# A change to a kernel

A Trainium2 kernel in Tile for eight cores. Each change is traced through the code before it is run; then its result is given, and at the end why.

## The inputs

From the reference program:

~~~python
D_MODEL = 1024
BATCH = 1
SEQ = 512
DEPTH = 2
CHUNK = 64
N_MIXERS = 2
MLSTM_HEADS = 4
MLSTM_DK = 128
MLSTM_DV = 256
CONV_W = 4
POOL_WINDOWS = (2, 4, 8, 16)
POOL_GROUPS = 4
POOL_GW = D_MODEL // POOL_GROUPS
MEM_LEN = 256
XATTN_HEADS = 4
XATTN_HD = D_MODEL // XATTN_HEADS
D_FF = 4 * D_MODEL
N_A = (DEPTH + 1) // 2
N_B = DEPTH // 2
ALPHA = (2 * DEPTH) ** 0.25
BETA = (8 * DEPTH) ** -0.25
LN_EPS = 1e-5
kernel_name = "hybrid_mlstm_pool_memxattn_trunk"
_drawn_inputs = setup_float32
def setup_float32(seed: int = 0) -> dict:
    key = jax.random.key(0)
    ks = jax.random.split(key, 20)
    H = MLSTM_HEADS
    nqk, nv = 2 * H * MLSTM_DK, H * MLSTM_DV
    p_in = nqk + nv + D_MODEL + 2 * H
    nrm = jax.random.normal
    f_bias = jnp.linspace(3.0, 6.0, H, dtype=jnp.float32)
    gate_b = jnp.concatenate([0.1 * nrm(ks[3], (N_A, H)),
                              f_bias[None, :] + 0.1 * nrm(ks[4], (N_A, H))], axis=-1)
    return {
        "x": nrm(ks[0], (BATCH, SEQ, D_MODEL), jnp.float32),
        "mem": nrm(ks[1], (BATCH, MEM_LEN, D_MODEL), jnp.float32),
        "mlstm_w_in": nrm(ks[2], (N_A, D_MODEL, p_in), jnp.float32) * D_MODEL ** -0.5,
        "mlstm_gate_b": gate_b,
        "mlstm_conv_w": nrm(ks[5], (N_A, CONV_W, nqk), jnp.float32) * CONV_W ** -0.5,
        "mlstm_norm_g": 1.0 + 0.02 * nrm(ks[6], (N_A, nv), jnp.float32),
        "mlstm_w_out": nrm(ks[7], (N_A, nv, D_MODEL), jnp.float32) * (nv ** -0.5) * BETA,
        "pool_w": nrm(ks[8], (N_B, POOL_GROUPS, POOL_GW, POOL_GW), jnp.float32) * (POOL_GW ** -0.5) * BETA,
        "pool_scale": 1.0 + 0.02 * nrm(ks[9], (N_B, D_MODEL), jnp.float32),
        "mem_w_kv": nrm(ks[10], (D_MODEL, 2 * D_MODEL), jnp.float32) * D_MODEL ** -0.5,
        "xattn_wq": nrm(ks[11], (DEPTH, D_MODEL, D_MODEL), jnp.float32) * D_MODEL ** -0.5,
        "xattn_wo": nrm(ks[12], (DEPTH, D_MODEL, D_MODEL), jnp.float32) * (D_MODEL ** -0.5) * BETA,
        "mlp_w1": nrm(ks[13], (DEPTH, D_MODEL, D_FF), jnp.float32) * D_MODEL ** -0.5,
        "mlp_b1": 0.01 * nrm(ks[14], (DEPTH, D_FF), jnp.float32),
        "mlp_w2": nrm(ks[15], (DEPTH, D_FF, D_MODEL), jnp.float32) * (D_FF ** -0.5) * BETA,
        "mlp_b2": 0.01 * nrm(ks[16], (DEPTH, D_MODEL), jnp.float32),
        "ln_g": 1.0 + 0.02 * nrm(ks[17], (DEPTH, 3, D_MODEL), jnp.float32),
        "ln_b": 0.02 * nrm(ks[18], (DEPTH, 3, D_MODEL), jnp.float32),
    }
def setup_float32(seed=0):
    import zlib
    import numpy as np
    out = dict(_drawn_inputs(seed))
    spreads = {}
    factors = {'mlstm_norm_g': 26.603, 'pool_scale': 25.277, 'mlp_b1': 8.0, 'mlp_b2': 6.289}
    for name, (base, spread) in spreads.items():
        noise = np.random.default_rng([zlib.crc32(name.encode()), seed]).standard_normal(out[name].shape)
        drawn = base * np.exp(spread * noise) if base else spread * noise
        out[name] = __import__('jax').numpy.asarray(drawn.astype(out[name].dtype))
    for name, factor in factors.items():
        out[name] = (out[name] * factor).astype(out[name].dtype)
    return out
def setup_inputs():
    return {k: jnp.asarray(v).astype(jnp.bfloat16) for k, v in setup_float32(0).items()}
~~~

## The kernel

This version passes the check below. Parts that the changes do not touch are left out, as marked.

~~~python
import numpy as np
import ml_dtypes
import concourse.bass as bass
from concourse import mybir
from concourse.libnrt import PhysicalAddress, get_dma_mask_from_physical, logical_to_physical_core_id
BF = mybir.dt.bfloat16
F32 = mybir.dt.float32
AF = mybir.ActivationFunctionType
OP = mybir.AluOpType
AX = mybir.AxisListType
GROUPS = [list(range(8))]
ALPHA = 4.0 ** 0.25
EPS = 1e-5
MESH = ("core_a", "core_b", "hbm")
def input_shard_spec():
    return {
        "mlp_w1": (None, None, MESH),
        "mlp_b1": (None, MESH),
        "mlp_w2": (None, MESH, None),
    }
def _tables():
    b = np.zeros((8, 80, 4, 64), np.float32)
    t = np.arange(64)
    for pid in range(8):
        for g in range(4):
            w = 2 ** (g + 1)
            cnt = np.minimum(64 * pid + t + 1, w).astype(np.float32)
            for s in range(80):
                d = s - 16
                inside = (d <= t) & (d > t - w) & (64 * pid + d >= 0)
                b[pid, s, g, :] = inside / cnt - (d == t)
    sel = np.zeros((8, 80, 64), np.float32)
    sel[:, 16 + t, t] = 1.0
    return np.concatenate([b.reshape(8 * 80, 256), sel.reshape(8 * 80, 64)], axis=1).astype(ml_dtypes.bfloat16)
def kernel(tc, ins, outs):
    nc = tc.nc
    out = outs[0]
    V, S, T, P, Y = nc.vector, nc.scalar, nc.tensor, nc.gpsimd, nc.sync
# ... lines 39 to 42 left out
    eye = np.eye(128, dtype=np.float32)
    idal_d = nc.inline_tensor(np.concatenate([eye, eye * np.float32(al_hi), eye * np.float32(al_lo)], axis=1).astype(ml_dtypes.bfloat16), name="c_idal")
    band_d = nc.inline_tensor(_tables(), name="c_band")
    pid = Y.partition_id()
    head = pid // 2
    mhalf = pid % 2
    SYNC = mybir.DependencyInfo(mybir.DependencyClass.Sync, mybir.DependencyReason.DATA)
    ET = mybir.EngineType
    with tc.sbuf_pool(name="keep", bufs=1) as kp, tc.psum_pool(name="psum", bufs=8) as pp, tc.manual_schedule(engines={ET.PE, ET.Activation, ET.DVE, ET.Pool}):
        cnt = [0]
        def uniq(n):
            cnt[0] += 1
            return f"{n}_{cnt[0]}"
        def psum(shape, dt=F32):
            return pp.tile(shape, dt, name=uniq("ps"), tag="ps", bufs=7)
        def sb(shape, dt, n, tag=None):
            return kp.tile(shape, dt, name=uniq(n), tag=tag or n, bufs=1)
        chain = []
        def bulk(out, in_, depth=3):
            d = Y.dma_start(out=out, in_=in_)
            if len(chain) >= depth:
                tc.add_manual_dep(d.ins, chain[-depth].ins.name, SYNC, reason="bulk loads in turn")
            chain.append(d)
            return d
        LOCAL = P.remote_dma_broadcast_local_sem_inc
        class Sends:
            def __init__(self, cc, slot):
                self.cc, self.slot, self.srcs = cc, cc.sems[slot], []
            def send(self, slot, dst, src, acquire, **how):
                inc = self.cc.remote_dma_broadcast_einops(dst, src, remote_sem=self.cc.sems[slot], local_sem=self.slot, **how)
                self.cc.wait_inc(self.cc.sems[slot], inc, acquire=[acquire])
                self.srcs.append(src)
            def done(self):
                self.cc.wait_inc(self.slot, LOCAL * len(self.srcs), acquire_for_writing=self.srcs, block_collective=True)
        S.preload_act_table_set("softplus")
        ident = sb([128, 128], BF, "ident")
        idal = sb([128, 2, 128], BF, "idal")
        tri = sb([128, 128], F32, "tri")
        ones_b = sb([128, 128], BF, "ones_b")
        ones_m = sb([128, 128], BF, "ones_m")
        one_r = sb([1, 128], BF, "one_r")
        one_f = sb([1, 1], F32, "one_f")
        lnb_c = sb([128, 1], F32, "lnb_c")
        eps_c = sb([128, 1], F32, "eps_c")
        wrm = sb([128, 512], BF, "wrm")
# ... lines 88 to 91 left out
        V.memset(vr[:], 0.0)
        V.memset(one_f[:], 1.0)
        V.memset(one_r[:], 1.0)
        V.memset(lnb_c[:], float(np.log(EPS / 2)))
        V.memset(ones_b[:], 1.0)
        V.memset(eps_c[:], EPS)
        V.memset(ones_m[:], 1.0 / 1024)
        P.memset(zero[:], 0.0)
        def warm(n, cols=512):
            pw_ = pp.tile([128, 512], F32, name=uniq("pwarm"), tag="pwarm", bufs=1)
            for _ in range(n):
                T.matmul(pw_[:, 0:cols], wrm[:, 0:128], wrm[:, 0:cols], start=True, stop=True)
        x_sb = sb([128, 4, 1024], BF, "x_sb")
        xf = ins["x"][0]
        Y.dma_start(out=ident[:], in_=idal_d[:, 0:128])
        S.dma_start(out=x_sb[:, 0, :], in_=xf[0:128, :])
        S.dma_start(out=x_sb[:, 1, :], in_=xf[128:256, :])
        S.dma_start(out=x_sb[:, 2:4, :], in_=xf[256:512, :].rearrange("(r p) f -> p r f", p=128))
        wv_ = ins["mlstm_w_in"][0].rearrange("(k p) n -> p k n", p=128)
        wg = sb([128, 8, 2], BF, "wg")
        cwb = sb([4, 2, 128], BF, "cwb")
        wk_s, wq_s, wv_s, wo_s = (sb([128, 8, 128], BF, n) for n in ("wk_s", "wq_s", "wv_s", "wo_s"))
        for g in range(2):
            Y.dma_start(out=wg[:, :, g:g + 1], in_=wv_[:, :, bass.ds(head + (3072 + 4 * g), 1)])
        Y.dma_start(out=cwb[:], in_=ins["mlstm_conv_w"][0].rearrange("j (a n) -> j a n", a=2)[:, :, bass.ds(head * 128, 128)])
        Y.dma_start(out=gb[:], in_=ins["mlstm_gate_b"].rearrange("o (g h) -> o g h", g=2)[:, :, bass.ds(head, 1)].partition_broadcast(128).rearrange("p o g h -> p (o g h)"))
        Y.dma_start(out=wk_s[:], in_=wv_[:, :, bass.ds(head * 128 + 512, 128)])
        Y.dma_start(out=wq_s[:], in_=wv_[:, :, bass.ds(head * 128, 128)])
        Y.dma_start(out=wv_s[:], in_=wv_[:, :, bass.ds(pid * 128 + 1024, 128)])
        Y.dma_start(out=idal[:].rearrange("p a b -> p (a b)"), in_=idal_d[:, 128:384])
        Y.dma_start(out=tri[:], in_=tri_d[:, :])
        lng, lnb = ins["ln_g"], ins["ln_b"]
        Y.dma_start(out=vr[0:48, :], in_=lng.rearrange("l j (c f) -> (l j c) f", f=128))
        Y.dma_start(out=vr[48:96, :], in_=lnb.rearrange("l j (c f) -> (l j c) f", f=128))
        Y.dma_start(out=vr[96:104, :], in_=ins["mlp_b1"].rearrange("l (c f) -> (l c) f", f=128))
        Y.dma_start(out=vr[104:105, :], in_=ins["mlstm_norm_g"][:, bass.ds(pid * 128, 128)])
        Y.dma_start(out=vr[105:121, :], in_=ins["mlp_b2"].rearrange("l (c f) -> (l c) f", f=128))
        chain.append(Y.dma_start(out=wo_s[:], in_=wv_[:, :, bass.ds(pid * 128 + 2048, 128)]))
        mem_sb = sb([128, 1024], BF, "mem_sb")
        bulk(mem_sb[:], ins["mem"][0][bass.ds(mhalf * 128, 128), :])
        wkv = ins["mem_w_kv"].rearrange("(k p) n -> p k n", p=128)
        wkh, wvh = sb([128, 8, 256], BF, "wkh"), sb([128, 8, 256], BF, "wvh")
        wqh, woh = [], []
        def load_qo(l):
            wqh.append(sb([128, 8, 256], BF, f"wqh{l}", "wqh"))
            woh.append(sb([128, 2, 1024], BF, f"woh{l}", "woh"))
            bulk(wqh[l][:], ins["xattn_wq"][l].rearrange("(k p) n -> p k n", p=128)[:, :, bass.ds(head * 256, 256)])
            return lambda: bulk(woh[l][:], ins["xattn_wo"][l][bass.ds(head * 256, 256), :].rearrange("(k p) n -> p k n", p=128))
        wout = sb([128, 8, 1024], BF, "wout")
        wov = ins["mlstm_w_out"][0].rearrange("(k p) n -> p k n", p=128)
        bulk(wkh[:], wkv[:, :, bass.ds(head * 256, 256)])
        then = load_qo(0)
        for c in range(4):
            bulk(wout[:, 2 * c:2 * c + 2, :], wov[:, 2 * c:2 * c + 2, :])
        bulk(wvh[:], wkv[:, :, bass.ds(head * 256 + 1024, 256)])
        then()
        rowp = sb([1, 2048], BF, "rowp")
        b1r, lbr = rowp[:, 0:1024].rearrange("p (l f) -> p l f", l=2), rowp[:, 1024:2048]
        al_r = sb([1, 2, 64], BF, "al_r")
        for i_, a_ in enumerate((al_hi, al_lo)):
            P.memset(al_r[:, i_, :], float(a_))
        w1, w2 = [], []
        def load_w1(l, half):
            if half == 0:
                w1.append(sb([128, 8, 512], BF, f"w1{l}", "w10" if l == 0 else "x_sb"))
            v1 = ins["mlp_w1"][l].rearrange("(k p) n -> p k n", p=128)
            bulk(w1[l][:, 4 * half:4 * half + 4, :], v1[:, 4 * half:4 * half + 4, :])
        def load_w2(l):
            w2.append(sb([128, 4, 1024], BF, f"w2{l}", "w20" if l == 0 else "xT"))
            v2 = ins["mlp_w2"][l].rearrange("(k p) n -> p k n", p=128)
            for c in range(2):
                bulk(w2[l][:, 2 * c:2 * c + 2, :], v2[:, 2 * c:2 * c + 2, :])
        warm(12)
        xT = sb([128, 8, 512], BF, "xT")
        def x_tr(r):
            for hf in range(2):
                pt = psum([128, 4, 128], BF)
                for k in range(4):
                    T.transpose(pt[:, k, :], x_sb[:, r, (hf * 4 + k) * 128:(hf * 4 + k + 1) * 128], ident[:])
                if hf == 0:
                    V.tensor_copy(xT[:, 0:4, r * 128:(r + 1) * 128], pt[:])
                else:
                    S.copy(xT[:, 4:8, r * 128:(r + 1) * 128], pt[:])
        x_tr(0)
        WG = sb([128, 8, 2, 64], BF, "WG")
        V.tensor_copy(WG[:], wg[:].unsqueeze(3).to_broadcast([128, 8, 2, 64]))
        x_tr(1)
        x_tr(2)
        pcw = psum([128, 8], BF)
        for a_ in range(2):
            T.transpose(pcw[:, a_ * 4:a_ * 4 + 4], cwb[:, a_, :], ident[0:4, 0:4])
        cwT = sb([128, 8], F32, "cwT")
        V.tensor_scalar(cwT[:], pcw[:], 1.0, None, OP.mult)
        x_tr(3)
        diag = sb([128, 8, 128], BF, "diag")
        for j in (4, 5, 6, 7, 0, 1, 2, 3):
            P.tensor_scalar(diag[:, j, :], ident[:], cwT[:, j:j + 1], None, OP.mult)
        psg = psum([128, 512])
        for k in range(8):
            T.matmul(psg[:], WG[:, k, :, :].rearrange("p a b -> p (a b)"), xT[:, k, :], start=(k == 0), stop=(k == 7))
        gbf = sb([128, 2], F32, "gbf")
        V.tensor_copy(gbf[:], gb[:])
        ngf = sb([128, 1], F32, "ngf")
        V.tensor_scalar(ngf[:], gb[:, 1:2], -1.0, None, OP.mult)
        f1 = lambda n, tag=None: sb([128, 512], F32, n, tag)
        l1, F, a, M = f1("l1"), f1("F"), f1("a"), f1("M")
        S.activation(l1[0:64, :], psg[64:128, :], AF.Softplus, bias=ngf[64:128, :], scale=-1.0)
        S.preload_act_table_set("exp_and_others")
        pus = []
        for ws in (wk_s, wq_s):
            pu = psum([128, 512])
            for k in range(8):
                T.matmul(pu[:], ws[:, k, :], xT[:, k, :], start=(k == 0), stop=(k == 7))
            pus.append(pu)
        us = []
        for qi in range(2):
            u = sb([128, 515], BF, f"u{qi}")
            P.memset(u[:, 0:3], 0.0)
            S.copy(u[:, 3:515], pus[qi][:])
            us.append(u)
        V.tensor_tensor_scan(F[0:64, :], l1[0:64, :], zero[0:64, :], 0.0, OP.add, OP.add)
        V.scalar_tensor_tensor(a[0:64, :], psg[0:64, :], gbf[0:64, 0:1], F[0:64, :], OP.add, OP.add)
        V.tensor_tensor_scan(M[0:64, :], a[0:64, :], a[0:64, :], 0.0, OP.max, OP.max)
        V.tensor_copy(M[64:128, :], M[0:64, :])
        Md = sb([128, 4, 128], F32, "Md")
        V.tensor_tensor(out=Md[:], in0=M[:].rearrange("p (j f) -> p j f", j=4),
                        in1=tri[:].unsqueeze(1).to_broadcast([128, 4, 128]), op=OP.add)
        mm = f1("mm")
        P.tensor_tensor(out=mm[0:64, :], in0=F[0:64, :], in1=M[0:64, :], op=OP.subtract)
        P.tensor_copy(mm[64:128, :], mm[0:64, :])
        qkT = []
        off = [0, 512, 896, 1152]
        W = sb([128, 1280], F32, "W")
        asc = sb([128, 4], F32, "asc")
        def w_exp(j):
            S.activation(W[:, off[j]:off[j] + 128], Md[:, j, :], AF.Exp, scale=-1.0, bias=asc[:, j:j + 1])
            if j < 3:
                S.activation(W[:, off[j] + 128:off[j] + 512 - 128 * j], M[:, (j + 1) * 128:], AF.Exp, scale=-1.0, bias=asc[:, j:j + 1])
        pcs, es = [], []
        for qi, cj in enumerate((4, 0)):
            pc = psum([128, 512])
            for j in range(4):
                T.matmul(pc[:], diag[:, cj + j, :], us[qi][:, j:j + 512], start=(j == 0), stop=(j == 3))
            pcs.append(pc)
        psa = psum([128, 4])
        for j in range(4):
            T.matmul(psa[:, j:j + 1], a[0:1, j * 128:(j + 1) * 128], one_f[:], start=True, stop=True)
        V.tensor_copy(asc[:], psa[:])
        for qi in range(2):
            e = f1(f"e_{qi}")
            S.activation(e[:], pcs[qi][:], AF.Tanh, scale=0.5)
            o_ = sb([128, 512], BF, f"qk{qi}")
            V.scalar_tensor_tensor(o_[:], e[:], 1.0, pcs[qi][:], OP.add, OP.mult)
            qkT.append(o_)
        w_exp(0)
        pvv = psum([128, 4, 128])
        for t in range(4):
            for k in range(8):
                T.matmul(pvv[:, t, :], xT[:, k, t * 128:(t + 1) * 128], wv_s[:, k, :], start=(k == 0), stop=(k == 7))
        kT, qT_ = qkT
        v_sb = sb([128, 4, 128], BF, "v_sb")
        for j in range(1, 4):
            w_exp(j)
        sc = sb([128, 1280], BF, "sc")
        pSs = []
        for j in range(4):
            n = 512 - 128 * j
            pS = psum([128, 512])
            T.matmul(pS[:, 0:n], kT[:, j * 128:(j + 1) * 128], qT_[:, j * 128:], start=True, stop=True)
            pSs.append(pS)
        pso_ = psum([128, 512])
        for k in range(8):
            T.matmul(pso_[:], wo_s[:, k, :], xT[:, k, :], start=(k == 0), stop=(k == 7))
        for j in range(4):
            n = 512 - 128 * j
            V.scalar_tensor_tensor(sc[:, off[j]:off[j] + n], pSs[j][:, 0:n], 0.25 * 128 ** -0.5, W[:, off[j]:off[j] + n], OP.mult, OP.mult)
            if j == 0:
                S.copy(v_sb[:], pvv[:])
        eo = f1("eo", "l1")
        S.activation(eo[:], pso_[:], AF.Tanh, scale=0.5)
        em2 = f1("em2", "a")
        S.activation(em2[:], mm[:], AF.Exp, scale=2.0, bias=lnb_c[:])
        pv = psum([128, 128], BF)
        T.transpose(pv[:], vr[:], ident[:])
        vec = sb([128, 121], F32, "vec")
        V.tensor_copy(vec[:], pv[:, 0:121])
        V.tensor_scalar(vec[:, 105:121], vec[:, 105:121], 0.125, None, OP.mult)
        gb2 = sb([128, 48, 2], BF, "gb2")
        V.tensor_scalar(gb2[:, :, 0], vec[:, 0:48], -1.0, None, OP.mult)
        V.tensor_copy(gb2[:, :, 1], vec[:, 48:96])
        hng = sb([128, 1], F32, "hng")
        V.tensor_scalar(hng[:], vec[:, 104:105], 0.5, None, OP.mult)
        sog = f1("sog", "e_0")
        V.tensor_scalar(sog[:], eo[:], 1.0, hng[:], OP.add, OP.mult)
        pnum, pden = psum([128, 512]), psum([128, 512])
        for j in range(4):
            n = 512 - 128 * j
            T.matmul(pnum[:, j * 128:], v_sb[:, j, :], sc[:, off[j]:off[j] + n], start=(j == 0), stop=(j == 3))
        for j in range(4):
            n = 512 - 128 * j
            T.matmul(pden[:, j * 128:], ones_b[:], sc[:, off[j]:off[j] + n], start=(j == 0), stop=(j == 3))
        hsq = sb([128, 512], BF, "hsq")
        S.activation(hsq[:], pnum[:], AF.Square)
        ysend = sb([128, 8, 128], BF, "ysend")
        V.tensor_tensor(out=ysend[:, :, 0:64], in0=pnum[:].rearrange("p (s f) -> p s f", s=8), in1=sog[:].rearrange("p (s f) -> p s f", s=8), op=OP.mult)
        da = f1("da", "e_1")
        S.activation(da[:], pden[:], AF.Square, scale=float(np.sqrt(EPS / 2)))
        V.tensor_tensor(out=da[:], in0=da[:], in1=em2[:], op=OP.max)
        pssq = psum([128, 512])
        T.matmul(pssq[:], ones_b[:], hsq[:], start=True, stop=True)
        ysent = V.scalar_tensor_tensor(ysend[:, :, 64:128], pssq[:].rearrange("p (s f) -> p s f", s=8), 1.0 / 256, da[:].rearrange("p (s f) -> p s f", s=8), OP.mult, OP.add)
        S.preload_act_table_set("natural_log_exp_and_others")
        x0 = sb([128, 8, 64], BF, "x0")
        Y.dma_start(out=x0[:], in_=xT[:, :, bass.ds(pid * 64, 64)])
        chain.extend([ysent] * 3)
        load_w1(0, 0)
        yr = sb([128, 8, 128], BF, "yr")
        memT = sb([128, 8, 128], BF, "memT")
        KT, VT = sb([128, 2, 128], BF, "KT"), sb([128, 2, 128], BF, "VT")
        ev_eng, last_evac = [0], [None]
        def evac(dst, src, scale=None, on=None):
            ev_eng[0] ^= 1
            if on is V or (on is None and ev_eng[0]):
                if scale is None:
                    d = V.tensor_copy(dst, src)
                else:
                    d = V.tensor_scalar(dst, src, scale, None, OP.mult)
            elif scale is None:
                d = S.copy(dst, src)
            else:
                d = S.activation(dst, src, AF.Copy, scale=scale)
            last_evac[0] = d
        def mem_t():
            for hf in range(2):
                pt = psum([128, 4, 128], BF)
                for k in range(4):
                    T.transpose(pt[:, k, :], mem_sb[:, (hf * 4 + k) * 128:(hf * 4 + k + 1) * 128], ident[:])
                evac(memT[:, hf * 4:hf * 4 + 4, :], pt[:], on=(V, S)[hf])
        def mem_kv(dst, w, on):
            pk = psum([128, 2, 128])
            for dt in range(2):
                for k in range(8):
                    T.matmul(pk[:, dt, :], w[:, k, dt * 128:(dt + 1) * 128], memT[:, k, :], start=(k == 0), stop=(k == 7))
            evac(dst[:], pk[:], on=on)
# ... lines 336 to 339 left out
            def tr(hf):
                for dt in range(2):
                    pt = psum([128, 4, 128], BF)
                    for k in range(4):
                        T.transpose(pt[:, k, :], wqh[l][:, hf * 4 + k, dt * 128:(dt + 1) * 128], ident[:])
                    evac(wqT[l][:, dt, hf * 512:(hf + 1) * 512], pt[:].rearrange("p a b -> p (a b)"), on=(V, S)[dt])
# ... lines 346 to 354 left out
        def g_mm(l, sd_, k0, mid=None):
            Gm = sb([128, 9, 128], BF, f"Gm{l}", "Gm")
            for lo, hi in ((0, 4), (4, 8), (8, 9)):
                pg = psum([128, hi - lo, 128])
                for k in range(lo, hi):
                    for dt in range(2):
                        T.matmul(pg[:, k - lo, :], wqT[l][:, dt, k * 128:(k + 1) * 128], KT[:, dt, :], start=(dt == 0), stop=(dt == 1))
                if lo == 4 and mid:
                    mid()
                evac(Gm[:, lo:hi, :], pg[:], 1.0 / 16, on=V if lo == 4 else S)
                if lo == 0:
                    send_gh(sd_, k0, Gs[l][0], Gm[:, 0:4, :].rearrange("p a b -> p (a b)"))
            return lambda: send_gh(sd_, k0 + 1, Gs[l][1], Gm[:, 4:9, :].rearrange("p a b -> p (a b)"))
        def h_mm(l):
            Hm = sb([128, 2, 512], BF, f"Hm{l}", "Hm")
            for n in range(2):
                ph = psum([128, 512])
                for dt in range(2):
                    T.matmul(ph[:], VT[:, dt, :], woh[l][:, dt, n * 512:(n + 1) * 512], start=(dt == 0), stop=(dt == 1))
                evac(Hm[:, n, :], ph[:], on=(S, V)[n])
            return Hm
        def send_gh(sd_, slot, dst, mine):
            sd_.send(slot, dst[:], mine, dst[:], repeat="R p f -> S p R f")
        Gs, Hs = [], []
        def gh_tiles(l):
            Gs.append([sb([128, 8, 512], BF, f"Ga{l}", "Ga"), sb([128, 8, 640], BF, f"Gb{l}", "Gb")])
            Hs.append([sb([128, 8, 512], BF, f"H{n}_{l}", f"H{n}") for n in range(2)])
        gh_tiles(0)
        with tc.collective(replica_groups=GROUPS, shared_outs=[yr[:]] + [t[:] for t in Gs[0] + Hs[0]], sems=6) as cc:
            first = Sends(cc, 5)
            first.send(0, yr[:], ysend[:], yr[:], rearrange="R P S F -> S P R F")
            mem_t()
            q_tr(0, lambda: mem_kv(KT, wkh, V))
            yrv = yr[:].rearrange("p (h b) f -> p h b f", h=4)
            sq = sb([128, 4, 64], F32, "sq_y")
            def y_scale():
                V.tensor_tensor(out=sq[:], in0=yrv[:, :, 0, 64:128], in1=yrv[:, :, 1, 64:128], op=OP.add)
                V.tensor_scalar(sq[:], sq[:], 2.0 ** -60, 2.0 ** 60, OP.max, OP.min)
                S.activation(sq[:], sq[:], AF.Ln)
                S.activation(sq[:], sq[:], AF.Exp, scale=-0.5)
            g_mm(0, first, 1, y_scale)()
            chain.extend([last_evac[0]] * 3)
            load_w1(0, 1)
            mem_kv(VT, wvh, S)
            yn = sb([128, 8, 64], BF, "yn")
            for b in range(2):
                V.tensor_tensor(out=yn[:].rearrange("p (h b) f -> p h b f", h=4)[:, :, b, :], in0=yrv[:, :, b, 0:64], in1=sq[:], op=OP.mult)
            Hm = h_mm(0)
            for n in range(2):
                send_gh(first, 3 + n, Hs[0][n], Hm[:, n, :])
        class Rows:
            def __init__(self, nr=64, parts=((0, 4), (4, 6), (6, 8))):
                self.nr, self.parts = nr, parts
                self.t = [psum([128, hi - lo, nr]) for lo, hi in parts]
            def at(self, lo, hi=None):
                for (a_, b_), t_ in zip(self.parts, self.t):
                    if a_ <= lo < b_:
                        return t_[:, lo - a_:(hi or lo + 1) - a_, :], (hi or lo + 1) == b_
        def add_alpha(r, X, parts):
            for (lo, hi), t_ in zip(r.parts, r.t):
                if (lo, hi) in parts:
                    for i_ in range(2):
                        T.matmul(t_[:], idal[:, i_, :], X[:, lo:hi, :], start=False, stop=(i_ == 1))
        def colmm(r, w, xs, X, K=8):
            for c in range(8):
                dst, last = r.at(c)
                first = any(c == lo for lo, hi in r.parts)
                for k in range(K):
                    T.matmul(dst[:, 0, :], w(k, c), xs(k), start=(first and k == 0), stop=False)
                if last:
                    add_alpha(r, X, [p_ for p_ in r.parts if p_[1] == c + 1])
        class Norm:
            def __init__(self, r, idx, scaled, halves=0, res=None):
                self.halves, self.res = halves, res
                self.r, self.nr, self.idx, self.scaled = r, r.nr, idx, scaled
                nr = r.nr
                self.rs = sb([128, 8, 2, 80], BF, "ln_rs")[:, :, :, 0:nr]
                self.rb = self.rs[:, :, 0, :]
                self.rg = sb([128, 8, 64], BF, "ln_rg", f"ln_rg{idx % 2}") if scaled else None
                if not halves:
                    self.st = psum([128, 2, nr])
            def gv(self, b_, lo, hi, nr):
                return vec[:, b_ + self.idx * 8 + lo:b_ + self.idx * 8 + hi].unsqueeze(2).to_broadcast([128, hi - lo, nr])
            def take(self, lo, hi):
                src = self.r.at(lo, hi)[0]
# ... lines 440 to 443 left out
                else:
                    V.scalar_tensor_tensor(self.rb[:, lo:hi, :], self.res[:, lo:hi, :], ALPHA, src, OP.mult, OP.add)
                    S.activation(self.rs[:, lo:hi, 1, :], self.rb[:, lo:hi, :], AF.Square)
                def late():
                    if self.halves:
                        self.row_sums(lo, hi, self.halves)
                    if not self.halves:
                        for c in range(lo, hi):
                            T.matmul(self.st[:], ones_m[:], self.rs[:, c, :, :], start=(c == 0), stop=(c == 7))
                return late
            def stats(self):
                nr, st = self.nr, self.st
                v = sb([128, 80], F32, "ln_v")[:, 0:nr]
                dup = lambda t: t.unsqueeze(1).to_broadcast([128, 2, nr])
                self.mean = sb([128, 160], F32, "ln_mean")[:, 0:2 * nr].rearrange("p (a b) -> p a b", a=2)
                self.rstd = sb([128, 160], F32, "ln_rstd")[:, 0:2 * nr].rearrange("p (a b) -> p a b", a=2)
                S.activation(v, st[:, 0, :], AF.Square)
                V.tensor_copy(self.mean, dup(st[:, 0, :]))
                V.tensor_tensor(out=v, in0=st[:, 1, :], in1=v, op=OP.subtract)
                V.tensor_scalar(v, v, 0.0, EPS, OP.max, OP.add)
                S.activation(v, v, AF.Ln)
                if self.scaled:
                    self.sd = sb([128, 2, 64], BF, "ln_sd")
                    S.activation(self.sd[64:128, 0, :], v[64:128, :], AF.Exp, scale=0.5)
                    V.tensor_copy(self.sd[0:64, 0, :], self.mean[0:64, 0, :])
                S.activation(self.rstd, dup(v), AF.Exp, scale=-0.5)
            def rr(self):
                return S.activation(self.sd[:, 1, :], self.rstd[:, 0, :], AF.Square)
            def whole(self, X, E=None, lo=0, hi=8):
                E = E or P
                nr = self.nr
                t = sb([128, 8, 80], F32, "ln_t" if E is P else "ln_tv")[:, lo:hi, 0:nr]
                bc = lambda u: u[:, 0, :].unsqueeze(1).to_broadcast([128, hi - lo, nr])
                E.tensor_tensor(out=t, in0=self.rb[:, lo:hi, :], in1=bc(self.mean), op=OP.subtract)
                E.tensor_tensor(out=t, in0=t, in1=bc(self.rstd), op=OP.mult)
                E.tensor_tensor(out=t, in0=t, in1=self.gv(0, lo, hi, nr), op=OP.mult)
                E.tensor_tensor(out=X[:, lo:hi, :], in0=t, in1=self.gv(48, lo, hi, nr), op=OP.add)
            def on_rows(self):
                pm = psum([128, 1])
                T.matmul(pm[:], self.rstd[0:1, :, :].rearrange("p a b -> p (a b)"), one_f[:], start=True, stop=True)
                sr = sb([128, 2], F32, "ln_sr")
                V.tensor_copy(sr[:, 1:2], pm[:])
                return sr
            def row_sums(self, lo, hi, halves):
                if lo == 0:
                    self.pm = psum([128, 2])
                for h in range(halves):
                    for c in range(lo, hi):
                        for j in range(2):
                            T.matmul(self.pm[h * 64:h * 64 + self.nr, j:j + 1], self.rs[:, c, j, :], ones_m[:, 0:1], start=(c == 0 and j == 0), stop=(c == 7 and j == 1))
            def row_stats(self, n, also=None):
                pm, sr = self.pm, sb([128, 3], F32, "ln_sr")
                v = sb([128, 1], F32, "ln_vr")
                V.tensor_copy(sr[0:n, 0:1], pm[0:n, 0:1])
                V.scalar_tensor_tensor(v[0:n, :], sr[0:n, 0:1], sr[0:n, 0:1], pm[0:n, 1:2], OP.mult, OP.subtract)
                if also:
                    also()
                V.tensor_scalar(v[0:n, :], v[0:n, :], -1.0, 0.0, OP.mult, OP.max)
                S.activation(v[0:n, :], v[0:n, :], AF.Ln, bias=eps_c[0:n, :])
                S.activation(sr[0:n, 1:2], v[0:n, :], AF.Exp, scale=-0.5)
                return sr
            def take_all(self, between=None):
                late = None
                for lo, hi in self.r.parts:
                    late = self.take(lo, hi)
                    if between:
                        between(lo, hi, late)
                    else:
                        late()
        def attention(l, r0, idx, hl):
            G, H = Gs[l], Hs[l]
            nm = Norm(r0, idx, True)
            pS = psum([128, 2, 256])
            def scores(lo, hi):
                for k in range(lo, hi):
                    for hp in range(2):
                        T.matmul(pS[hp * 64:(hp + 1) * 64, :, :].rearrange("p a b -> p (a b)"), nm.rg[:, k, :] if k < 8 else nm.sd[:, 0, :],
                                 G[k // 4 if k < 8 else 1][:, hp * 4:hp * 4 + 4, (k % 4 if k < 8 else 4) * 128:(k % 4 if k < 8 else 4) * 128 + 128], start=(k == 0), stop=(k == 8))
            lates = []
            warm(1)
            nm.take_all(lambda lo, hi, late: lates.append(late))
            scores(0, 4)
            for late in lates:
                late()
            scores(4, 8)
            nm.stats()
            warm(1)
            scores(8, 9)
            sr = nm.on_rows()
            X = sb([128, 8, 64], BF, "X")
# ... lines 534 to 536 left out
            for hh in range(2):
                V.tensor_reduce(nmx[:, hh:hh + 1], pS[:, hh, :], AX.X, OP.max, negate=True)
                V.tensor_scalar(nmx[:, hh:hh + 1], nmx[:, hh:hh + 1], sr[:, 1:2], None, OP.mult)
            Pe = sb([128, 2, 256], BF, "Pe")
            sm, rs = sb([128, 2], F32, "sm"), sb([128, 2], F32, "rsm")
            PT = sb([128, 2, 2, 128], BF, "PT")
            D = sb([128, 2, 128], BF, "D")
            for hh in range(2):
                S.activation(Pe[:, hh, :], pS[:, hh, :], AF.Exp, scale=sr[:, 1:2], bias=nmx[:, hh:hh + 1], accum_out=sm[:, hh:hh + 1])
            late = hl()
            for hh in range(2):
                V.reciprocal(rs[:, hh:hh + 1], sm[:, hh:hh + 1])
                V.tensor_scalar(D[:, hh, :], ident[:], rs[:, hh:hh + 1], None, OP.mult)
            for hh in range(2):
                pP = psum([128, 2, 128])
                for mt in range(2):
                    T.matmul(pP[:, mt, :], Pe[:, hh, mt * 128:(mt + 1) * 128], D[:, hh, :], start=True, stop=True)
                if hh == 0:
                    S.copy(PT[:, hh, :, :], pP[:])
                else:
                    V.tensor_copy(PT[:, hh, :, :], pP[:])
                warm(2)
            late()
            order = [0, 1, 4, 5, 2, 3, 6, 7]
            colmm(r, lambda k, c: H[c // 4][:, order[k], (c % 4) * 128:(c % 4 + 1) * 128],
                  lambda k: PT[:, (order[k] // 2) % 2, order[k] % 2, (order[k] // 4) * 64:(order[k] // 4) * 64 + 64], X)
            return r
        later = []
        PIECES = [(0, 2), (2, 4), (4, 6), (6, 7), (7, 8)]
        A1s = {}
        def prep_mlp(l):
            gw = sb([128, 8, 128], BF, f"gw{l}", "gw")
            P.memset(gw[:], 0.0)
            P.tensor_copy(gw[:].rearrange("p k (c e) -> p k c e", c=2)[:, :, :, 0], gb2[:, l * 24 + 8:l * 24 + 16, :])
            A1s[l] = sb([128, 512], BF, f"A1{l}", "A1")
            def run():
                pa = psum([128, 512])
                for k in range(8):
                    T.matmul(pa[:], gw[:, k, :], w1[l][:, k, :], start=(k == 0), stop=False)
                T.matmul(pa[:], e64[:], b1r[:, l, :], start=False, stop=True)
                return lambda: S.copy(A1s[l][:], pa[:])
            return run
        def mlp(l, r0, idx, nr, fill=None):
            np_ = len(PIECES)
            evp = [sb([128, 8, 2, 64], BF, f"ev{p}", ("diag", "e_1", "mm", "e_0")[p]) for p in range(4)]
            STt = sb([128, 8, 2, 64], BF, "STt", "memT")
            src = [sb([128, 8, (hi - lo) * 80], BF, f"src{p}", ("wk_s", "wq_s", "wv_s", "wo_s", "WG")[p])[:, :, 0:(hi - lo) * nr] for p, (lo, hi) in enumerate(PIECES)]
            rcv = [sb([128, 8, (hi - lo) * 80], BF, f"rcv{p}", ("l1", "F", "a", "M", "Md")[p])[:, :, 0:(hi - lo) * nr] for p, (lo, hi) in enumerate(PIECES)]
            h0 = nr - 64
            nm = Norm(r0, idx, True)
            (first if l == 0 else later.pop()).done()
            with tc.collective(replica_groups=GROUPS, shared_outs=[t[:] for t in evp] + [STt[:]], sems=6) as cc:
                sends = Sends(cc, 5)
                def send(lo, hi, late):
                    late()
                    for p in range(lo // 2, hi // 2):
                        sends.send(p, evp[p][:].rearrange("p r a b -> p r (a b)"), nm.rg[:, 2 * p:2 * p + 2, :].rearrange("p a b -> p (a b)"), evp[p][:], repeat="R p f -> S p R f")
                nm.take_all(send)
                nm.stats()
                rr_ = nm.rr()
                sends.send(4, STt[:].rearrange("p r a b -> p r (a b)"), nm.sd[:].rearrange("p a b -> p (a b)"), STt[:], repeat="R p f -> S p R f")
            Xr = sb([128, 8, nr], BF, "Xr" if l == 0 else "X")
            nm.whole(Xr[:, :, h0:nr])
            outs_ = list(rcv)
            if l == 0:
                HX = sb([128, 8, 128], BF, "HX", "ysend")
                gh_tiles(1)
                outs_ += [HX[:]] + [t[:] for t in Gs[1] + Hs[1]]
# ... lines 605 to 613 left out
            with tc.collective(replica_groups=GROUPS, shared_outs=outs_, sems=1 + np_ + (5 if l == 0 else 0)) as cc:
                sends = Sends(cc, np_)
                if l == 0:
                    sends.send(np_ + 1, HX[:], hs[:].rearrange("p a b -> p (a b)"), HX[:], repeat="R p f -> S p R f")
                    Y.dma_start(out=Xr[:, :, 0:16], in_=HX[:, bass.ds((pid + 7) % 8, 1), :].rearrange("p r (a b) -> p (r a) b", a=8))
                ph = [psum([128, 512]) for _ in range(4)]
                h2 = [sb([128, 512], BF, f"h2{m}", ("u0", "u1", "qk0", "qk1")[m]) for m in range(4)]
                def w1mm(m, k):
                    T.matmul(ph[m][:], w1[l][:, k, m * 128:(m + 1) * 128], evp[k // 2][:, :, k % 2, :], start=(k == 0), stop=False)
                for k in range(6):
                    for m in range(4):
                        w1mm(m, k)
                for m in range(4):
                    if l == 0 and m == 0:
                        q_tr(1)
                    if l == 0 and m == 2:
                        rest = g_mm(1, sends, np_ + 2, fill0_mid)
                    for k in (6, 7):
                        w1mm(m, k)
                    T.matmul(ph[m][:], A1s[l][:, m * 128:(m + 1) * 128], STt[:, :, 0, :], start=False, stop=True)
                    hr = sb([128, 512], BF, f"hr{m % 2}", ("v_sb", "hsq")[m % 2])
# ... lines 635 to 641 left out
                def w2mm(c, k):
                    if c not in pz:
                        pz[c] = psum([128, 512])
                    T.matmul(pz[c][:], w2[l][:, k, c * 128:(c + 1) * 128], h2[k][:], start=(k == 0), stop=(k == 3))
# ... lines 646 to 651 left out
                    def cp(dst, v_):
                        if c % 2:
                            return S.activation(dst, v_, AF.Identity, bias=b2)
                        return V.tensor_scalar(dst, v_, b2, None, OP.add)
# ... lines 656 to 670 left out
                if l == 0:
                    rest()
                    for n in range(2):
                        send_gh(sends, np_ + 4 + n, Hs[1][n], Hm[:, n, :])
# ... lines 675 to 678 left out
            r = Rows(nr)
            ln = Norm(r, idx + 1, False, 1 if l == 0 else 2, Xr)
            late = None
            for p, (lo, hi) in enumerate(PIECES):
                dst, last = r.at(lo, hi)
                for rr in range(8):
                    T.matmul(dst, ident[:], rcv[p][:, rr, :].rearrange("p (a b) -> p a b", b=nr), start=(rr == 0 and any(lo == q[0] for q in r.parts)), stop=(rr == 7 and last))
                if last:
                    if late:
                        late()
                    late = ln.take(*[q for q in r.parts if q[1] == hi][0])
            late()
            return ln
        pw = sb([128, 8, 256], BF, "pw", "wkh")
        psc = sb([128, 2, 1024], BF, "psc", "wvh")
        band = sb([80, 5, 64], BF, "band")
        chain.extend([last_evac[0]] * 3)
        bulk(psc[:, 0, :], ins["pool_scale"][0].partition_broadcast(128))
        bulk(psc[0:80, 1, :], lng[0, 2, :].partition_broadcast(80))
        bulk(band[:].rearrange("p a b -> p (a b)"), band_d[bass.ds(pid * 80, 80), :])
        e64 = sb([1, 128], BF, "e64")
        P.memset(e64[:], 0.0)
        P.memset(e64[:, 64:65], 1.0)
        pre0 = prep_mlp(0)
        r = Rows()
        colmm(r, lambda k, c: wout[:, k, c * 128:(c + 1) * 128], lambda k: yn[:, k, :], x0)
        Y.dma_start(out=lbr, in_=lnb[0, 2:3, :])
        Y.dma_start(out=b1r, in_=ins["mlp_b1"][:, :].unsqueeze(0))
        r = attention(0, r, 0, pre0)
        pws = sb([128, 8, 256], BF, "pws", "W")
        def fold_pool(gp):
            sl = slice(gp * 2, gp * 2 + 2)
            P.tensor_tensor(out=pws[:, sl, :], in0=pw[:, sl, :], in1=psc[:, 0, gp * 256:(gp + 1) * 256].unsqueeze(1).to_broadcast([128, 2, 256]), op=OP.mult)
        def fill0(last):
            chain.extend([last] * 3)
            load_qo(1)()
            load_w2(0)
        def fill0_mid():
            chain.extend([last_evac[0]] * 3)
            bulk(pw[:], ins["pool_w"][0].rearrange("g (k p) n -> p (g k) n", p=128))
            load_w1(1, 0)
            load_w1(1, 1)
        def fill0_late(last):
            chain.extend([last] * 3)
            load_w2(1)
            for ch in range(2):
                bulk(gfin[ch * 64:(ch + 1) * 64, 0, :], lng[1, 2, ch * 512:(ch + 1) * 512].partition_broadcast(64))
                bulk(gfin[ch * 64:(ch + 1) * 64, 1, :], lnb[1, 2, ch * 512:(ch + 1) * 512].partition_broadcast(64))
        gfin = sb([128, 2, 512], BF, "gfin", "sc")
        ln = mlp(0, r, 1, 80, fill0)
        xg = sb([80, 1024], BF, "xr")
# ... lines 730 to 740 left out
        def rows_g(n):
            V.scalar_tensor_tensor(xg[:, n * 512:(n + 1) * 512], pts[n][:].rearrange("p a b -> p (a b)"), sr[0:80, 0:1], psc[0:80, 1, n * 512:(n + 1) * 512], OP.subtract, OP.mult)
# ... lines 743 to 770 left out
        def fill1():
            fin.extend(sb([128, 8, 256], BF, f"fin{n}", ("wqh", "woh")[n]) for n in range(2))
            return fin
# ... lines 774 to 812 left out
~~~

## The check

Each version is built for the chip and then run in the instruction-level simulator with its race detector on. The run must end, and the outputs must be finite and agree with the reference within bounds. A version can fail by a data race, a semaphore race, a deadlock, NaN or inf, wrong values, a read of memory that it has not written, or a refusal by the build. The simulator fills memory that was never written with NaN and refuses most reads of bytes that still belong to an earlier tile. Tile gives a tile its slot at its first write; tiles of one tag take their slots in the order in which the code first writes them, while other ready work may be reordered; a deadlock over slots is found when the kernel is built. The race detector takes semaphore waits and drains, with what follows from them, as order. Queue order serves between TensorE's matmuls and transposes, except in the row-tile case below; on another engine it does not order a compute instruction's write after an earlier compute instruction's read, whatever the distance. It also counts as data races, when nothing orders them, two engines on one PSUM bank and 32-partition quadrant, reads included; two matmuls from different row tiles of one tiling mode into one bank and quadrant; and two Pool instructions in which different Q7 cores both read or both write the same 16 partitions, the cores being counted from each operand's start partition. A wait on an engine's compute instruction covers its earlier compute instructions. Most reads of SBUF or PSUM bytes last written under another tensor's name are refused, padding included.

## Change 1, to the kernel above

~~~diff
--- before.py
+++ after.py
@@ -46,6 +46,8 @@
     pid = Y.partition_id()
     head = pid // 2
     mhalf = pid % 2
+    ppid = P.partition_id()
+    phead = ppid // 2
     SYNC = mybir.DependencyInfo(mybir.DependencyClass.Sync, mybir.DependencyReason.DATA)
     ET = mybir.EngineType
     with tc.sbuf_pool(name="keep", bufs=1) as kp, tc.psum_pool(name="psum", bufs=8) as pp, tc.manual_schedule(engines={ET.PE, ET.Activation, ET.DVE, ET.Pool}):
@@ -106,13 +108,13 @@
         Y.dma_start(out=ident[:], in_=idal_d[:, 0:128])
         S.dma_start(out=x_sb[:, 0, :], in_=xf[0:128, :])
         S.dma_start(out=x_sb[:, 1, :], in_=xf[128:256, :])
-        S.dma_start(out=x_sb[:, 2:4, :], in_=xf[256:512, :].rearrange("(r p) f -> p r f", p=128))
+        S.dma_start(out=x_sb[:, 2, :], in_=xf[256:384, :])
+        S.dma_start(out=x_sb[:, 3, :], in_=xf[384:512, :])
         wv_ = ins["mlstm_w_in"][0].rearrange("(k p) n -> p k n", p=128)
-        wg = sb([128, 8, 2], BF, "wg")
+        wg = sb([128, 8, 8], BF, "wg")
         cwb = sb([4, 2, 128], BF, "cwb")
         wk_s, wq_s, wv_s, wo_s = (sb([128, 8, 128], BF, n) for n in ("wk_s", "wq_s", "wv_s", "wo_s"))
-        for g in range(2):
-            Y.dma_start(out=wg[:, :, g:g + 1], in_=wv_[:, :, bass.ds(head + (3072 + 4 * g), 1)])
+        Y.dma_start(out=wg[:], in_=wv_[:, :, 3072:3080])
         Y.dma_start(out=cwb[:], in_=ins["mlstm_conv_w"][0].rearrange("j (a n) -> j a n", a=2)[:, :, bass.ds(head * 128, 128)])
         Y.dma_start(out=gb[:], in_=ins["mlstm_gate_b"].rearrange("o (g h) -> o g h", g=2)[:, :, bass.ds(head, 1)].partition_broadcast(128).rearrange("p o g h -> p (o g h)"))
         Y.dma_start(out=wk_s[:], in_=wv_[:, :, bass.ds(head * 128 + 512, 128)])
@@ -144,7 +146,6 @@
         for c in range(4):
             bulk(wout[:, 2 * c:2 * c + 2, :], wov[:, 2 * c:2 * c + 2, :])
         bulk(wvh[:], wkv[:, :, bass.ds(head * 256 + 1024, 256)])
-        then()
         rowp = sb([1, 2048], BF, "rowp")
         b1r, lbr = rowp[:, 0:1024].rearrange("p (l f) -> p l f", l=2), rowp[:, 1024:2048]
         al_r = sb([1, 2, 64], BF, "al_r")
@@ -161,7 +162,7 @@
             v2 = ins["mlp_w2"][l].rearrange("(k p) n -> p k n", p=128)
             for c in range(2):
                 bulk(w2[l][:, 2 * c:2 * c + 2, :], v2[:, 2 * c:2 * c + 2, :])
-        warm(12)
+        warm(6)
         xT = sb([128, 8, 512], BF, "xT")
         def x_tr(r):
             for hf in range(2):
@@ -174,7 +175,8 @@
                     S.copy(xT[:, 4:8, r * 128:(r + 1) * 128], pt[:])
         x_tr(0)
         WG = sb([128, 8, 2, 64], BF, "WG")
-        V.tensor_copy(WG[:], wg[:].unsqueeze(3).to_broadcast([128, 8, 2, 64]))
+        for g in range(2):
+            P.tensor_copy(WG[:, :, g, :], wg[:, :, bass.ds(phead + 4 * g, 1)].to_broadcast([128, 8, 64]))
         x_tr(1)
         x_tr(2)
         pcw = psum([128, 8], BF)
@@ -186,6 +188,8 @@
         diag = sb([128, 8, 128], BF, "diag")
         for j in (4, 5, 6, 7, 0, 1, 2, 3):
             P.tensor_scalar(diag[:, j, :], ident[:], cwT[:, j:j + 1], None, OP.mult)
+        x0 = sb([128, 8, 64], BF, "x0")
+        P.tensor_copy(x0[:], xT[:, :, bass.ds(ppid * 64, 64)])
         psg = psum([128, 512])
         for k in range(8):
             T.matmul(psg[:], WG[:, k, :, :].rearrange("p a b -> p (a b)"), xT[:, k, :], start=(k == 0), stop=(k == 7))
@@ -204,15 +208,22 @@
                 T.matmul(pu[:], ws[:, k, :], xT[:, k, :], start=(k == 0), stop=(k == 7))
             pus.append(pu)
         us = []
-        for qi in range(2):
+        asc = sb([128, 4], F32, "asc")
+        def u_copy(qi):
             u = sb([128, 515], BF, f"u{qi}")
             P.memset(u[:, 0:3], 0.0)
             S.copy(u[:, 3:515], pus[qi][:])
             us.append(u)
+        u_copy(0)
         V.tensor_tensor_scan(F[0:64, :], l1[0:64, :], zero[0:64, :], 0.0, OP.add, OP.add)
         V.scalar_tensor_tensor(a[0:64, :], psg[0:64, :], gbf[0:64, 0:1], F[0:64, :], OP.add, OP.add)
+        P.tensor_copy(a[64:128, :], a[0:64, :])
+        am = sb([128, 4, 128], F32, "am", "W")
+        P.tensor_tensor(out=am[:], in0=a[:].rearrange("p (j f) -> p j f", j=4), in1=ident[:].unsqueeze(1).to_broadcast([128, 4, 128]), op=OP.mult)
+        u_copy(1)
         V.tensor_tensor_scan(M[0:64, :], a[0:64, :], a[0:64, :], 0.0, OP.max, OP.max)
         V.tensor_copy(M[64:128, :], M[0:64, :])
+        V.tensor_reduce(asc[:], am[:], AX.X, OP.add)
         Md = sb([128, 4, 128], F32, "Md")
         V.tensor_tensor(out=Md[:], in0=M[:].rearrange("p (j f) -> p j f", j=4),
                         in1=tri[:].unsqueeze(1).to_broadcast([128, 4, 128]), op=OP.add)
@@ -222,7 +233,6 @@
         qkT = []
         off = [0, 512, 896, 1152]
         W = sb([128, 1280], F32, "W")
-        asc = sb([128, 4], F32, "asc")
         def w_exp(j):
             S.activation(W[:, off[j]:off[j] + 128], Md[:, j, :], AF.Exp, scale=-1.0, bias=asc[:, j:j + 1])
             if j < 3:
@@ -233,10 +243,6 @@
             for j in range(4):
                 T.matmul(pc[:], diag[:, cj + j, :], us[qi][:, j:j + 512], start=(j == 0), stop=(j == 3))
             pcs.append(pc)
-        psa = psum([128, 4])
-        for j in range(4):
-            T.matmul(psa[:, j:j + 1], a[0:1, j * 128:(j + 1) * 128], one_f[:], start=True, stop=True)
-        V.tensor_copy(asc[:], psa[:])
         for qi in range(2):
             e = f1(f"e_{qi}")
             S.activation(e[:], pcs[qi][:], AF.Tanh, scale=0.5)
@@ -259,18 +265,6 @@
             pS = psum([128, 512])
             T.matmul(pS[:, 0:n], kT[:, j * 128:(j + 1) * 128], qT_[:, j * 128:], start=True, stop=True)
             pSs.append(pS)
-        pso_ = psum([128, 512])
-        for k in range(8):
-            T.matmul(pso_[:], wo_s[:, k, :], xT[:, k, :], start=(k == 0), stop=(k == 7))
-        for j in range(4):
-            n = 512 - 128 * j
-            V.scalar_tensor_tensor(sc[:, off[j]:off[j] + n], pSs[j][:, 0:n], 0.25 * 128 ** -0.5, W[:, off[j]:off[j] + n], OP.mult, OP.mult)
-            if j == 0:
-                S.copy(v_sb[:], pvv[:])
-        eo = f1("eo", "l1")
-        S.activation(eo[:], pso_[:], AF.Tanh, scale=0.5)
-        em2 = f1("em2", "a")
-        S.activation(em2[:], mm[:], AF.Exp, scale=2.0, bias=lnb_c[:])
         pv = psum([128, 128], BF)
         T.transpose(pv[:], vr[:], ident[:])
         vec = sb([128, 121], F32, "vec")
@@ -281,6 +275,18 @@
         V.tensor_copy(gb2[:, :, 1], vec[:, 48:96])
         hng = sb([128, 1], F32, "hng")
         V.tensor_scalar(hng[:], vec[:, 104:105], 0.5, None, OP.mult)
+        pso_ = psum([128, 512])
+        for k in range(8):
+            T.matmul(pso_[:], wo_s[:, k, :], xT[:, k, :], start=(k == 0), stop=(k == 7))
+        for j in range(4):
+            n = 512 - 128 * j
+            V.scalar_tensor_tensor(sc[:, off[j]:off[j] + n], pSs[j][:, 0:n], 0.25 * 128 ** -0.5, W[:, off[j]:off[j] + n], OP.mult, OP.mult)
+            if j == 0:
+                S.copy(v_sb[:], pvv[:])
+        em2 = f1("em2", "a")
+        S.activation(em2[:], mm[:], AF.Exp, scale=2.0, bias=lnb_c[:])
+        eo = f1("eo", "l1")
+        S.activation(eo[:], pso_[:], AF.Tanh, scale=0.5)
         sog = f1("sog", "e_0")
         V.tensor_scalar(sog[:], eo[:], 1.0, hng[:], OP.add, OP.mult)
         pnum, pden = psum([128, 512]), psum([128, 512])
@@ -301,9 +307,8 @@
         T.matmul(pssq[:], ones_b[:], hsq[:], start=True, stop=True)
         ysent = V.scalar_tensor_tensor(ysend[:, :, 64:128], pssq[:].rearrange("p (s f) -> p s f", s=8), 1.0 / 256, da[:].rearrange("p (s f) -> p s f", s=8), OP.mult, OP.add)
         S.preload_act_table_set("natural_log_exp_and_others")
-        x0 = sb([128, 8, 64], BF, "x0")
-        Y.dma_start(out=x0[:], in_=xT[:, :, bass.ds(pid * 64, 64)])
         chain.extend([ysent] * 3)
+        then()
         load_w1(0, 0)
         yr = sb([128, 8, 128], BF, "yr")
         memT = sb([128, 8, 128], BF, "memT")
@@ -393,8 +398,6 @@
                 S.activation(sq[:], sq[:], AF.Ln)
                 S.activation(sq[:], sq[:], AF.Exp, scale=-0.5)
             g_mm(0, first, 1, y_scale)()
-            chain.extend([last_evac[0]] * 3)
-            load_w1(0, 1)
             mem_kv(VT, wvh, S)
             yn = sb([128, 8, 64], BF, "yn")
             for b in range(2):
@@ -402,6 +405,8 @@
             Hm = h_mm(0)
             for n in range(2):
                 send_gh(first, 3 + n, Hs[0][n], Hm[:, n, :])
+            chain.extend([last_evac[0]] * 3)
+            load_w1(0, 1)
         class Rows:
             def __init__(self, nr=64, parts=((0, 4), (4, 6), (6, 8))):
                 self.nr, self.parts = nr, parts
@@ -543,7 +548,7 @@
             D = sb([128, 2, 128], BF, "D")
             for hh in range(2):
                 S.activation(Pe[:, hh, :], pS[:, hh, :], AF.Exp, scale=sr[:, 1:2], bias=nmx[:, hh:hh + 1], accum_out=sm[:, hh:hh + 1])
-            late = hl()
+            hl()
             for hh in range(2):
                 V.reciprocal(rs[:, hh:hh + 1], sm[:, hh:hh + 1])
                 V.tensor_scalar(D[:, hh, :], ident[:], rs[:, hh:hh + 1], None, OP.mult)
@@ -555,8 +560,6 @@
                     S.copy(PT[:, hh, :, :], pP[:])
                 else:
                     V.tensor_copy(PT[:, hh, :, :], pP[:])
-                warm(2)
-            late()
             order = [0, 1, 4, 5, 2, 3, 6, 7]
             colmm(r, lambda k, c: H[c // 4][:, order[k], (c % 4) * 128:(c % 4 + 1) * 128],
                   lambda k: PT[:, (order[k] // 2) % 2, order[k] % 2, (order[k] // 4) * 64:(order[k] // 4) * 64 + 64], X)
@@ -569,12 +572,17 @@
             P.memset(gw[:], 0.0)
             P.tensor_copy(gw[:].rearrange("p k (c e) -> p k c e", c=2)[:, :, :, 0], gb2[:, l * 24 + 8:l * 24 + 16, :])
             A1s[l] = sb([128, 512], BF, f"A1{l}", "A1")
+            def rest():
+                pa = A1s[l, "psum"]
+                for k in range(4, 8):
+                    T.matmul(pa[:], gw[:, k, :], w1[l][:, k, :], start=False, stop=False)
+                T.matmul(pa[:], e64[:], b1r[:, l, :], start=False, stop=True)
+                S.copy(A1s[l][:], pa[:])
             def run():
-                pa = psum([128, 512])
-                for k in range(8):
+                pa = A1s[l, "psum"] = pp.tile([128, 512], F32, name=uniq("ps_a"), tag="pwarm", bufs=1)
+                for k in range(4):
                     T.matmul(pa[:], gw[:, k, :], w1[l][:, k, :], start=(k == 0), stop=False)
-                T.matmul(pa[:], e64[:], b1r[:, l, :], start=False, stop=True)
-                return lambda: S.copy(A1s[l][:], pa[:])
+            A1s[l, "rest"] = rest
             return run
         def mlp(l, r0, idx, nr, fill=None):
             np_ = len(PIECES)
@@ -595,6 +603,7 @@
                 nm.stats()
                 rr_ = nm.rr()
                 sends.send(4, STt[:].rearrange("p r a b -> p r (a b)"), nm.sd[:].rearrange("p a b -> p (a b)"), STt[:], repeat="R p f -> S p R f")
+            A1s[l, "rest"]()
             Xr = sb([128, 8, nr], BF, "Xr" if l == 0 else "X")
             nm.whole(Xr[:, :, h0:nr])
             outs_ = list(rcv)
@@ -692,7 +701,6 @@
         pw = sb([128, 8, 256], BF, "pw", "wkh")
         psc = sb([128, 2, 1024], BF, "psc", "wvh")
         band = sb([80, 5, 64], BF, "band")
-        chain.extend([last_evac[0]] * 3)
         bulk(psc[:, 0, :], ins["pool_scale"][0].partition_broadcast(128))
         bulk(psc[0:80, 1, :], lng[0, 2, :].partition_broadcast(80))
         bulk(band[:].rearrange("p a b -> p (a b)"), band_d[bass.ds(pid * 80, 80), :])
~~~

### Trace

1. Hunks in order.
 - Pool gets `ppid`, `phead`.
 - The x load splits in two; `wg` becomes [128,8,8] with one DMA.
 - `then()` moves after `ysent`; `warm(12)` becomes `warm(6)`.
 - `WG` is built by two Pool copies at a register offset; `x0` becomes a Pool copy of `xT`.
 - `asc` comes from `am` (tag "W") through a Pool partition copy, a Pool multiply and a DVE reduce. `psa` goes.
 - `pv`/`vec` move ahead of `pso_`; `em2` ahead of `eo`.
 - `load_w1(0, 1)` moves behind the H sends; one `chain.extend` before `psc` goes.
 - `prep_mlp` splits into `run` (k 0–3) and `rest` (k 4–7, bias row, copy), with its bank under tag "pwarm". Two `warm(2)` go.

2. Indices. `p_in` = 1024 + 1024 + 1024 + 8 = 3080, so `3072:3080` is the whole gate block, [128,8,8]. Core 0 reads columns 0 and 4, core 5 columns 2 and 6, core 7 columns 3 and 7, matching the old `head + (3072 + 4 * g)`. The [128,8,1] slice broadcasts to [128,8,64], the shape of `WG[:, :, g, :]`. For `x0`, `ppid*64` ends at 448+64 = 512, inside `xT`. Operands are in SBUF, legal for Pool.

3. Is `xT` whole before `x0` reads it? `x_tr(3)` stands earlier; its `V.tensor_copy` and `S.copy` write the last columns, and Tile tracks the dependency. `add_alpha` reads `x0` much later.

4. Values of `asc`. Column p of `WG` repeats one gate over 64 columns, so all rows of `a[0:64]` are equal; after the copy all 128 rows are. `am[p,j,f] = a[p,128j+f]*ident[p,f]` keeps only f = p. The sum over X gives a[128j+p], which the four `psa` matmuls gave. Shapes [128,4,128] to [128,4], all fp32 output. Right values.

5. Tag "W" with bufs=1: `am` (2048 B) is first written, then `W` (5120 B), then `pws`. `am` is last read by `V.tensor_reduce(asc[:], am[:], AX.X, OP.add)`; `w_exp(0)` needs `asc` in any case, so `W` follows without a cycle.

6. PSUM slots, seven of tag "ps". When `pso_` is written, `pvv`, four `pS`, `pv` and `pso_` could be live: seven. `pnum` and `pden` need two to go. `vec` now precedes the `sc` products on DVE and waits only for the `pv` transpose; the products free `pS`. Act copies `pvv` after the exponentials. Nothing waits in a circle.

7. The "pwarm" bank. Both printed `warm(1)` calls in `attention` come before `hl()`, and the `warm(2)` between `run` and `rest` is removed. `run` opens with start at k=0; `rest` continues with start=False in the same bank, which no printed matmul touches in between. The Trainium skill's PSUM page limits the `first_mm` clear to one bank, so groups in other banks leave the partial sum. The left-out lines of `attention`, `take` and `mlp` cannot be checked for another `warm`.

8. Loads. `then()` after three `ysent` entries waits on `ysent`; `h_mm(0)` needs `woh` only later. `load_w1(0, 1)` waits on the last H evacuation, which needs nothing from w1; `run` reads chunks 0–3 and `rest` 4–7. The first `psc` load sees an evacuation at `chain[-3]`, and Tile holds tag "wvh" until `mem_kv(VT, wvh, S)` has read it. No cycle. `load_qo` created `woh[0]` before the closure ran, so its name is unchanged.

9. Pool neighbours of `P.tensor_copy(a[64:128, :], a[0:64, :])`. Counting cores from each operand's start, core 0 reads partitions 0–15 and writes 64–79; core 3 writes 112–127. Before it on Pool stand the eight `diag` products, the `x0` copy and `P.memset(u[:, 0:3], 0.0)` for u0. These start at partition 0 with 128 partitions, so core 4 writes 64–79. Different cores write the same 16 partitions, which the check counts.

10. Does a wait order that pair? The copy waits for DVE's `V.scalar_tensor_tensor(a[0:64, :], ...)`. That needs `psg` and `F`; `psg` needs `WG` and `xT`, and `F` needs `l1` and `zero`. The Pool work behind those is the `WG` copies and the `zero` memset, earlier than `diag`, `x0` and the u0 memset. `diag` is consumed by the `pc` matmuls, u0 by the same, `x0` by `add_alpha`: all later than `a`. Act's `S.copy(u[:, 3:515], pus[qi][:])` also follows the softplus, so `l1` carries nothing about the memset. The Trainium skill's GPSIMD page says consecutive Pool instructions are no barrier between Q7 cores, so queue position does not close it.

11. The other side of the copy is different. The `am` multiply reads `a[64:128]`, which the copy wrote, a true dependency for which Tile emits a wait, so copy and multiply are ordered. The older `mm[64:128]` copy reads `mm[0:64]` from the Pool subtraction right before it; a wait on that covers all earlier Pool work, u1 memset included. The new copy has no such Pool producer, since its input comes from DVE.

12. Must the two touch the same bytes for the rule to apply? The u0 columns, `x0` and `a` are distinct bytes. The rule as worded names the 16 partitions, includes reads against reads, and stands beside the PSUM bank rule, which is also regardless of address. On that wording the pair counts; if equal bytes are needed, it does not, and this is the main uncertainty.

13. Weighing. Indices, values, slots, the split accumulation and the load chain hold on the printed lines. What remains is the shifted Pool write to partitions 64–127 by cores 0–3 against the unordered full-height Pool writes before it by cores 4–7. The forecast is a data race there, with a pass the alternative if the detector asks for overlapping bytes.

Verdict before the run: it fails with a data race (chance of passing: 42 in 100).

### Result

The version passed the check.

## Why change 1 passed

A near version was refused by the build:

~~~text
ValueError: I-291: neuron-cc cannot compile the DMA traced at kernel.py:259. Its source access pattern on a_49_263 is [[1, 128], [128, 4], [1, 1]] ([step, count] in elements, after Bass reshaped it to match the other side), starting at element 0. Dim 0 has a step of 1, but dim 0 on SB visits partitions, which are 512 elements apart in this tensor. To stay inside one partition, make that partition dim 0 with a count of 1 and put the steps in later dims, for example tile[p : p + 1, :].rearrange("o (a b) -> o a b", b=...). To visit several partitions, step a multiple of 512 elements, or issue one DMA for each step of dim 0.
~~~

From that version to this one:

~~~diff
--- before.py
+++ after.py
@@ -218,8 +218,11 @@
         V.tensor_tensor_scan(F[0:64, :], l1[0:64, :], zero[0:64, :], 0.0, OP.add, OP.add)
         V.scalar_tensor_tensor(a[0:64, :], psg[0:64, :], gbf[0:64, 0:1], F[0:64, :], OP.add, OP.add)
-        S.dma_start(out=asc[:], in_=a[0:1, :].rearrange("o (j p) -> (o p) j", p=128))
+        P.tensor_copy(a[64:128, :], a[0:64, :])
+        am = sb([128, 4, 128], F32, "am", "W")
+        P.tensor_tensor(out=am[:], in0=a[:].rearrange("p (j f) -> p j f", j=4), in1=ident[:].unsqueeze(1).to_broadcast([128, 4, 128]), op=OP.mult)
         u_copy(1)
         V.tensor_tensor_scan(M[0:64, :], a[0:64, :], a[0:64, :], 0.0, OP.max, OP.max)
         V.tensor_copy(M[64:128, :], M[0:64, :])
+        V.tensor_reduce(asc[:], am[:], AX.X, OP.add)
         Md = sb([128, 4, 128], F32, "Md")
         V.tensor_tensor(out=Md[:], in0=M[:].rearrange("p (j f) -> p j f", j=4),
~~~

`asc` must hold a[128j+p] on partition p, while `a[0:1, :]` holds the row along one partition. The near version tried to turn it with `a[0:1, :].rearrange("o (j p) -> (o p) j", p=128)`. The message shows the result: dim 0 steps 1 element, while partitions are 512 elements apart. The Trainium skill's DMA page gives the rule for the SBUF side of a DMA: the partition comes from dim 0 alone, and later steps run inside that partition's row.

This version asks for no such pattern. All 64 rows of `a[0:64]` are equal, `P.tensor_copy(a[64:128, :], a[0:64, :])` fills the rest, and the product with `ident` leaves only f = p in each block of 128. `V.tensor_reduce(asc[:], am[:], AX.X, OP.add)` adds that one value to zeros. Every operand steps partitions by whole rows.

The easiest place to break is the copy: Pool cores 0 to 3 write partitions 64 to 127, which cores 4 to 7 then read for `am`. That is a tracked dependency on `a`, so Tile puts a wait there. `W` takes the slot of `am` only after the reduce, which `w_exp` needs anyway. Against the `diag`, `x0` and u0 memset writes on Pool to partitions 64 to 127, no printed line shows an order; the run reports no race there, and why is not shown. The chip was not run.

The trace in hindsight. Step 13 went wrong, and with it either the count in steps 9 and 12 ("which the check counts") or the missing order in step 10. Step 12 noted that "The u0 columns, `x0` and `a` are distinct bytes" and still counted the pair; step 13 made it the forecast. It assumed both that no order exists beyond the printed data dependencies and that the detector reports such a pair whatever the bytes. Neither was established. The check as printed names the 16 partitions and does not say whether the bytes must overlap. The run does not tell whether byte overlap is required or Tile ordered the pair, and it does not show the hazard absent on a chip.

Steps 2, 4, 5 and 8 hold on recounting: 3080 columns, a[128j+p], 2048 and 5120 B in tag "W", and an evacuation at `chain[-3]`. Step 11 rightly closed the copy against the `am` multiply. No step compared the new route with a direct transposing DMA, the fault of the near version.

To carry over. When a row on one SBUF partition must become a column, check that dim 0 of every SBUF access pattern steps whole partition rows; a mask and a free-dim reduce meet this if the row is already on every partition. For a Pool copy to other partitions, find the wait before the Pool instruction that reads the copied rows.
